# A change to a kernel

A Trainium2 kernel in raw Bass. Each change is traced through the code before it is run; then its result is given, and at the end why.

## The inputs

From the reference program:

~~~python
D_MODEL = 1024
BATCH = 1
SEQ = 512
DEPTH = 2
DEC_BATCH = 8
DEC_SEQ = 8
PAST_LEN = 512
PAGE_SIZE = 128
HEAD_DIM = 64
ML_HEADS = 4
RW_HEADS = 4
NSA_HEADS = 8
NSA_KV_HEADS = 2
NSA_GROUP = NSA_HEADS // NSA_KV_HEADS
ML_WIDTH = ML_HEADS * HEAD_DIM
RW_WIDTH = RW_HEADS * HEAD_DIM
NSA_WIDTH = NSA_HEADS * HEAD_DIM
KV_WIDTH = NSA_KV_HEADS * HEAD_DIM
MIX_WIDTH = ML_WIDTH + RW_WIDTH + NSA_WIDTH
ML_CHUNK = 64
ML_CONV = 4
ML_NORM_EPS = 1e-6
RW_LORA_W = 64
RW_LORA_A = 64
RW_LORA_G = 128
RW_GN_EPS = 64e-5
CMP_LEN = 32
CMP_STRIDE = 16
CMP_HID = 128
SEL_BLOCK = 64
SEL_TOPN = 8
WINDOW = 512
Q_BLOCK = 64
ROPE_THETA = 10000.0
D_FF = 2816
N_EXPERTS = 8
TOP_K = 2
D_EXP = 1408
RMS_EPS = 1e-6
NEG = -1e30
SEL_NEG = -1e9
FORCE_BONUS = 1e3
ML_COLS = 4 * ML_WIDTH + 2 * ML_HEADS
RW_COLS = 3 * RW_WIDTH + RW_LORA_W + RW_LORA_A + RW_LORA_G
NSA_COLS = NSA_WIDTH + 6 * KV_WIDTH + 3 * NSA_HEADS
N_IN = ML_COLS + RW_COLS + NSA_COLS
~~~

The reference program's inputs, by name, type and shape:

~~~text
x_prompt: float32 [1, 512, 1024]
x_sample: float32 [8, 8, 1024]
cache_nsa_kv: float32 [2, 40, 128, 4, 2, 64]
cache_win_kv: float32 [2, 8, 512, 2, 2, 64]
state_mlstm_C: float32 [2, 8, 4, 64, 64]
state_mlstm_n: float32 [2, 8, 4, 64]
state_mlstm_m: float32 [2, 8, 4]
state_mlstm_conv: float32 [2, 8, 3, 512]
state_rwkv_S: float32 [2, 8, 4, 64, 64]
state_rwkv_shift: float32 [2, 8, 1024]
page_table: int32 [8, 4]
norm_mix_w: float32 [2, 1024]
w_in: float32 [2, 1024, 3360]
ml_conv_w: float32 [2, 4, 512]
ml_conv_b: float32 [2, 512]
ml_b_i: float32 [2, 4]
ml_b_f: float32 [2, 4]
ml_norm_w: float32 [2, 256]
rw_mu: float32 [2, 1024]
rw_w0: float32 [2, 256]
rw_w2: float32 [2, 64, 256]
rw_a0: float32 [2, 256]
rw_a2: float32 [2, 64, 256]
rw_g2: float32 [2, 128, 256]
rw_k_k: float32 [2, 256]
rw_k_a: float32 [2, 256]
rw_r_k: float32 [2, 4, 64]
rw_ln_w: float32 [2, 256]
rw_ln_b: float32 [2, 256]
nsa_cmp_pos: float32 [2, 2, 32, 64]
nsa_cmp_w1: float32 [2, 2, 2048, 128]
nsa_cmp_w2: float32 [2, 2, 128, 64]
w_out: float32 [2, 1024, 1024]
norm_ffn_w: float32 [2, 1024]
ffn_w1: float32 [1, 1024, 2816]
ffn_w3: float32 [1, 1024, 2816]
ffn_w2: float32 [1, 2816, 1024]
moe_router: float32 [1, 1024, 8]
moe_w1: float32 [1, 8, 1024, 1408]
moe_w3: float32 [1, 8, 1024, 1408]
moe_w2: float32 [1, 8, 1408, 1024]
norm_final_w: float32 [1024]
~~~

## The kernel

This version passes the check below. Parts that the changes do not touch are left out, as marked.

~~~python
from contextlib import ExitStack
import numpy as np
# ... lines 3 to 8 stand in the diff
AX = mybir.AxisListType
P = 128
D = 1024
KD = D // P
SEQ = 512
NB = 8
TS = 8
NS_TOK = NB * TS
T = SEQ + NS_TOK
PT = SEQ // P
TILES = [(i * P, P) for i in range(PT)] + [(SEQ, NS_TOK)]
DEPTH = 2
PAST = 512
PAGES = PAST // P
HD = 64
CMP = 31
# ... lines 25 to 27 left out
FC = 11
# ... lines 29 to 33 left out
NCH = 27
_v = {}
_n = 0
for _name, _w in (("nmix", 8), ("nffn", 8), ("convw", 16), ("convb", 4), ("mu", 8), ("w0", 2), ("a0", 2),
# ... lines 38 to 43 left out
def tables():
# ... lines 45 to 56 left out
    half = HD // 2
# ... lines 58 to 61 left out
    up = i[:, None] <= i[None, :]
# ... lines 63 to 107 left out
def table_layout():
    at, col = {}, 0
    for k, v in tables().items():
        at[k] = (col, v.shape[0], v.shape[1])
        col += v.shape[1]
    return at, col
TAB, TAB_W = table_layout()
# ... lines 115 to 117 left out
class Chain:
    def __init__(self, eng, sem):
        self.eng, self.sem, self.n = eng, sem, 0
    def __call__(self, ins, *signals):
        self.n += 1
        ins.then_inc(self.sem, 1)
        self.eng.wait_ge(self.sem, self.n)
        for s in signals:
            self.eng.sem_inc(s, 1)
class Space:
    def __init__(self, buf, start, end):
        self.buf, self.at, self.end = buf, start, end
    def take(self, *dims):
        n = int(np.prod(dims))
        assert self.at + n <= self.end, (self.at, n, self.end)
        v = self.buf[:, self.at:self.at + n]
        self.at += n
        if len(dims) == 2:
            v = v.rearrange("p (a b) -> p a b", b=dims[1])
        elif len(dims) == 3:
            v = v.rearrange("p (a b c) -> p a b c", b=dims[1], c=dims[2])
        elif len(dims) == 4:
            v = v.rearrange("p (a b c d) -> p a b c d", b=dims[1], c=dims[2], d=dims[3])
        return v
def build(nc, A):
    with ExitStack() as ctx:
        sems = {}
        FIRST = ("mix_norm", "proj_", "w_in_", "conv_", "shift_", "f_", "exp_args", "m_rows", "rows_", "m_out", "ml_",
                 "rw_", "hn_")
        SECOND = ("cmp_", "rope_", "at_", "sa_", "cw", "pages_", "qpages_", "qwin", "wo_", "w_out_", "ffn_norm", "rt_")
        shared, used = [], {True: 0, False: 0}
        def S(name):
            if name not in sems:
                part = name.startswith(FIRST)
                if part or name.startswith(SECOND):
                    if used[part] == len(shared):
                        shared.append(ctx.enter_context(nc.semaphore(f"part_{len(shared)}")))
                    sems[name] = shared[used[part]]
                    used[part] += 1
                else:
                    sems[name] = ctx.enter_context(nc.semaphore(name))
# ... lines 159 to 181 stand in the diff
        vec = sm.take(NV)
        state_in = sm.take(ST_W)
        state_out = sm.take(OUT_W)
        m0_in = sm.take(NB)
        nfin = sm.take(8)
# ... lines 187 to 191 left out
        router = sm.take(8, 8)
# ... lines 193 to 203 left out
        def V(name, k=0, lo=0, hi=P):
            c = VEC[name] + k
            return vec[lo:hi, c:c + 1]
# ... lines 207 to 218 stand in the diff
            return pad[:, c, h + SEQ:].rearrange("p (b t) -> p b t", t=h + TS)[:, :, j:j + n]
        sp2 = Space(arena, 0, ARENA)
        R = sp2.take(12, T)
# ... lines 222 to 234 left out
        sp3 = Space(arena, 0, ARENA)
# ... lines 236 to 254 left out
        Dt = cols_buf[:, 2560:3072]
# ... lines 256 to 258 left out
        kmask = cols_buf[:, 2048:2560].rearrange("p (b t) -> p b t", b=NB)
        rmask = Nb.rearrange("p (b t) -> p b t", b=NB)
        umask = cols_buf[:, 0:1024].rearrange("p (b c) -> p b c", b=NB)
        vmask = cols_buf[:, 1024:2048].rearrange("p (b c) -> p b c", b=NB)
        hsq = tk_flat[:, 0:2560].rearrange("p (g d) -> p g d", d=HD)
        def kr(j, i, which, n, lo=0, hi=P):
            o = 2 * TILES[i][0] + which * n
            return KR[lo:hi, j, o:o + n]
        sp4 = Space(arena, 0, ARENA)
# ... lines 268 to 278 left out
        sp5 = Space(arena, 0, 9 * 1024 + 4096)
        skq = sp5.take(4, 512)
        wkq = sp5.take(4, 512)
        svq = sp5.take(4, PAGES, P)
        wvq = sp5.take(4, 4, P)
        Sb = sp5.take(2, T)
# ... lines 285 to 347 stand in the diff
                    a(nc.scalar.copy(pad_p(qkpad, c, 3, 3), bank(b)))
                    a(nc.scalar.copy(pad_s(qkpad, c, 3, 3), s64), S("proj_out"))
                elif 8 <= c < 16:
                    a(nc.scalar.copy(pad_p(rwpad, c - 8, 1, 1), bank(b)))
                    a(nc.scalar.copy(pad_s(rwpad, c - 8, 1, 1), s64), S("proj_out"))
                elif c == CGATE:
                    a(nc.scalar.activation(cols[:, c, 0:SEQ], bank(b), ACT.Identity, bias=V("gb")))
                    a(nc.scalar.activation(cols[:, c, SEQ:T], bank(b + 1, 64), ACT.Identity, bias=V("gb")), S("proj_out"))
                else:
                    a(nc.scalar.copy(cols[:, c, 0:SEQ], bank(b)))
                    a(nc.scalar.copy(cols[:, c, SEQ:T], bank(b + 1, 64)), S("proj_out"))
            nc.scalar.wait_ge(S("conv_done"), 4)
            for c in range(4):
                a(nc.scalar.activation(cols[:, c, :], cols[:, c, :], ACT.Silu))
# ... lines 362 to 518 left out
        def ml_act(a):
            ac = nc.scalar
            for i, (t0, n) in enumerate(TILES):
# ... lines 522 to 527 left out
                ac.sem_inc(S("ml_D"), 1)
                if i < 4:
                    ac.wait_ge(S("ml_h"), i + 1)
        def ml_dve(v):
# ... lines 532 to 551 left out
            for i, (t0, n) in enumerate(TILES):
# ... lines 553 to 565 left out
                num = ps_buf[0:n, 3, 0:260].rearrange("p (h d) -> p h d", h=4)
# ... lines 567 to 579 left out
                else:
# ... lines 581 to 589 left out
                    ve.sem_inc(S("ml_final"), 1)
# ... lines 591 to 632 left out
        def rwprep_act(a):
# ... lines 634 to 650 left out
            ac.sem_inc(S("rw_g_out"), 1)
# ... lines 652 to 657 left out
            ac.sem_inc(S("rw_kk_len"), 1)
# ... lines 659 to 664 left out
        def rwprep_dve(v):
# ... lines 666 to 682 left out
            ve.sem_inc(S("rw_rk"), 1)
# ... lines 684 to 692 left out
            ve.sem_inc(S("rw_cum"), 1)
# ... lines 694 to 814 left out
        def rw_dve(v):
# ... lines 816 to 818 left out
            for i, (t0, n) in enumerate(TILES):
# ... lines 820 to 842 left out
                ve.sem_inc(S("rw_inv"), 1)
# ... lines 844 to 867 left out
                else:
                    for j in range(2):
# ... lines 870 to 874 left out
                        ve.sem_inc(S("rw_umask"), 1)
# ... lines 876 to 881 left out
                    ve.sem_inc(S("rw_final"), 1)
# ... lines 883 to 921 left out
        def cmp_pe():
# ... lines 923 to 942 left out
            for j in range(2):
                pe.wait_ge(S("cw1_in"), 16 * (j + 1))
                if j == 0:
                    for b in range(NB):
                        pe.wait_ge(S(f"pages_{b}"), 16 * PAGES)
# ... lines 948 to 972 left out
        def cmp_dve(v):
            ve = nc.vector
            for r_, (c, q) in enumerate(ROPED):
                ve.wait_ge(S("rope_rot"), r_ + 1)
                b = 2 * (r_ % 2)
                dst = cols[:, c, :] if q is None else qrot[:, q, :]
# ... lines 979 to 988 left out
            for w, src in ((0, None), (1, qrot)):
                for i in range(4):
                    s_ = cols[:, CNQ + i, SEQ:T] if src is None else qrot[:, i, SEQ:T]
                    dst = qrs[:, w, :].rearrange("p (b i t) -> p b i t", i=4, t=TS)[:, :, i, :]
# ... lines 993 to 1015 left out
        def at_pe():
            pe = nc.tensor
            def scores(u):
                i, h, g, br = UNITS[u]
                lo, t0, n = 64 * g, P * i, width(u)
# ... lines 1021 to 1031 left out
                pe.matmul(ps_buf[:, u % 2, n - m:n], ident, mask, start=False, stop=True).then_inc(S("at_scores"), 1)
# ... lines 1033 to 1088 left out
        def at_dve(v):
            ve = nc.vector
            for s_ in range(NU + 2):
# ... lines 1092 to 1097 left out
                if 1 <= s_ <= NU:
# ... lines 1099 to 1107 left out
                    else:
                        ve.sem_inc(S("at_ready"), 1)
# ... lines 1110 to 1126 left out
        def sa_pe():
            pe = nc.tensor
            for u, (q, g) in enumerate(SU):
                lo = 64 * g
                qc = slice(128 * q, 128 * q + 128)
                if g == 0:
                    for b in range(4):
                        pe.wait_ge(S(f"qpages_{b}"), 16 * (2 * PAGES) * (q + 1))
# ... lines 1135 to 1142 left out
                pe.transpose(ps_buf[0:CMP, 2, 0:P], Sb[:, 0, 0:CMP], ident).then_inc(S("sa_T"), 1)
# ... lines 1144 to 1147 left out
                pe.matmul(bank(5, 9), PTb[0:CMP, 0, 0, :], tb("ov"), start=True, stop=True).then_inc(S("sa_pv"), 1)
                pe.wait_ge(S("sa_imp1"), u + 1)
                pe.matmul(bank(5, 9), tb("same"), impz, start=True, stop=True).then_inc(S("sa_imp"), 1)
                for br in (1, 2):
# ... lines 1152 to 1162 left out
                    pe.transpose(ps_buf[0:64, 3, 0:P], Sb[:, 0, SEQ:T], ident).then_inc(S("sa_T"), 1)
# ... lines 1164 to 1175 left out
        def sa_act(a):
            ac = nc.scalar
            for u in range(4):
                for br in range(3):
                    n = CMP if br == 0 else T
                    ac.wait_ge(S("sa_max"), 3 * u + br + 1)
                    src = bank(0, CMP) if br == 0 else Sb[:, 0, :]
# ... lines 1183 to 1190 left out
        def sa_dve(v):
# ... lines 1192 to 1194 left out
            for u, (q, g) in enumerate(SU):
                for br in range(3):
                    ve.wait_ge(S("sa_scores"), 3 * u + br + 1)
                    if br == 0:
                        src = bank(0, CMP)
                    else:
                        src = Sb[:, 0, :]
# ... lines 1202 to 1208 left out
                        v(ve.tensor_tensor(Sb[:, 0, SEQ:T], bank(1, 64), tb("newm")[:, 64 * q:64 * q + 64], ALU.add))
                    v(ve.tensor_reduce(st[:, 0:1], src, AX.X, ALU.max))
                    v(ve.tensor_scalar(st[:, 1:2], st[:, 0:1], -SCALE, None, ALU.mult), S("sa_max"))
                    ve.wait_ge(S("sa_exp"), 3 * u + br + 1)
                    v(ve.reciprocal(st[:, 3:4], st[:, 2:3]))
# ... lines 1214 to 1219 left out
                    if br == 0:
# ... lines 1221 to 1226 left out
                        v(ve.tensor_tensor(iw[:, 0:6], iw[:, 0:6], tb("rank")[:, 0:6], ALU.mult))
                        v(ve.tensor_reduce(iw[:, 6:7], iw[:, 0:6], AX.X, ALU.max))
                        v(ve.tensor_scalar(kbias[:, 1:7], tb("rank")[:, 0:6], iw[:, 6:7], NEG, ALU.is_equal, ALU.mult))
                        ve.sem_inc(S("sa_acc"), 1)
# ... lines 1231 to 1234 left out
            for q in range(2):
                for h in range(4):
                    v(ve.tensor_copy(hmix[:, 4 + h, SEQ + 32 * q:SEQ + 32 * q + 32].rearrange("p (b t) -> p b t", t=TS),
# ... lines 1238 to 1259 stand in the diff
                v(ve.tensor_tensor(x[:, c, 0:SEQ], x[:, c, 0:SEQ], bank(b), ALU.add))
                v(ve.tensor_tensor(x[:, c, SEQ:T], x[:, c, SEQ:T], bank(b + 1, 64), ALU.add), S("wo_out"))
        def rt_pe():
            pe = nc.tensor
# ... lines 1264 to 1285 stand in the diff
            a(ac.activation(lw[:, 7, 0:5], lw[:, 7, 0:5], ACT.Exp), S("rt_exp"))
        def rt_dve(v):
            ve = nc.vector
            def g5(k):
                return lw[:, k, :].rearrange("p (i e) -> p i e", i=5)
            def spread5(ap):
                return ap.unsqueeze(2).to_broadcast([P, 5, 8])
# ... lines 1293 to 1297 left out
            rank = tb("rrank").rearrange("p (i e) -> p i e", i=5)
# ... lines 1299 to 1306 left out
            v(ve.tensor_tensor(lw[:, 7, 0:5], m[1], m[0], ALU.subtract), S("rt_diff"))
            ve.wait_ge(S("rt_exp"), 1)
            v(ve.tensor_scalar(lw[:, 5, 0:5], lw[:, 7, 0:5], 1.0, None, ALU.add))
            v(ve.reciprocal(lw[:, 5, 0:5], lw[:, 5, 0:5]))
# ... lines 1311 to 1314 left out
            v(ve.tensor_scalar(lw[:, 0, :], lw[:, 0, :], -1.0, V("flag"), ALU.add, ALU.mult))
            v(ve.tensor_scalar(lw[:, 0, :], lw[:, 0, :], 1.0, None, ALU.add), S("rt_comb"))
# ... lines 1317 to 1398 stand in the diff
                m = k
                while m + 1 < len(own) and own[m + 1] == own[m] + 1:
                    m += 1
# ... lines 1402 to 1408 stand in the diff
            return 2 + 6 * l
        with nc.Block() as block:
            @block.vector
            def _(eng):
                v = Chain(eng, S("dve_chain"))
# ... lines 1414 to 1419 stand in the diff
                    proj_dve(v)
                    meet(eng, "dve")
                    rows_dve(v)
                    ml_dve(v)
                    eng.wait_ge(S("ml_outs"), 48)
                    meet(eng, "dve")
                    rwprep_dve(v)
                    rw_dve(v)
                    hn_dve(v)
                    eng.wait_ge(S("rw_outs"), 32)
                    iteration_ends(eng, "half")
                    cmp_dve(v)
                    meet(eng, "dve")
                    at_dve(v)
                    meet(eng, "dve")
                    sa_dve(v)
                    meet(eng, "dve")
# ... lines 1437 to 1451 stand in the diff
                eng.wait_ge(S("g_in"), 80)
                with eng.Fori(0, DEPTH) as l:
                    eng.wait_ge(S("small_in"), 48)
                    norm_act(a, "mix_norm", rstd)
                    proj_act(a)
                    meet(eng, "act")
                    rows_act(a)
                    ml_act(a)
                    meet(eng, "act")
                    rwprep_act(a)
                    hn_act(a)
                    iteration_ends(eng, "half")
                    cmp_act(a)
                    meet(eng, "act")
                    at_act(a)
# ... lines 1467 to 1485 stand in the diff
                    meet(eng, "pe")
                    ml_pe()
                    meet(eng, "pe")
                    rwprep_pe()
                    rw_pe()
                    hn_pe()
                    iteration_ends(eng, "half")
                    cmp_pe()
                    meet(eng, "pe")
                    at_pe()
                    meet(eng, "pe")
                    sa_pe()
                    meet(eng, "pe")
                    wo_pe()
                    meet(eng, "pe")
                    norm_pe("ffn_norm")
# ... lines 1502 to 1509 stand in the diff
            def _(eng):
                eng.dma_start(tab[:, :], A["tab"]).then_inc(S("g_in"), 16)
                eng.dma_start(x, A["x"]).then_inc(S("g_in"), 16)
                eng.dma_start(router, A["router"]).then_inc(S("g_in"), 16)
# ... lines 1514 to 1519 stand in the diff
                with eng.Fori(0, DEPTH) as l:
                    one = lambda name, k: A[name][bass.ds(k, 1)]
                    def ld(dst, name, k, sem):
                        eng.dma_start(dst, A[name][k]).then_inc(S(sem), 16)
# ... lines 1524 to 1529 left out
                    eng.dma_start(A["o_state"][l], state_out).then_inc(S("state_outs"), 16)
# ... lines 1531 to 1534 left out
                    eng.dma_start(A["o_m"][l], seg12[0:4, 2, :]).then_inc(S("ml_outs"), 16)
                    eng.wait_ge(S("ml_final"), 1)
                    eng.dma_start(A["o_Cp"][l], Cp).then_inc(S("ml_outs"), 16)
                    eng.dma_start(A["o_Cs"][l], Cs.rearrange("p j b c -> p (j b c)")).then_inc(S("ml_outs"), 16)
# ... lines 1539 to 1543 left out
                    eng.dma_start(A["o_Sp"][l], S0).then_inc(S("rw_outs"), 16)
                    eng.dma_start(A["o_Ss"][l], S0s.rearrange("p j b c -> p (j b c)")).then_inc(S("rw_outs"), 16)
                    clear("half")
# ... lines 1547 to 1549 left out
                    for b in range(NB):
                        for c in range(PAGES):
                            k = b * PAGES + c
                            pg = eng.value_load(page_buf[0:1, k:k + 1], min_val=0, max_val=pages - 1)
                            eng.dma_start(ckb[:, b, :, P * c:P * c + P],
                                          A["pages_k"][l * pages + pg][:, 0:2, :]).then_inc(S(f"pages_{b}"), 16)
                    eng.wait_ge(S("rope_out"), 6)
                    eng.dma_start(A["o_kv"][l], cols[:, CCK:CCK + 4, :]).then_inc(S("kv_outs"), 16)
                    eng.dma_start(A["o_wkv"][l], cols[:, CWK:CWK + 2, :]).then_inc(S("kv_outs"), 16)
# ... lines 1559 to 1561 left out
                    for q in range(2):
                        if q:
                            eng.wait_ge(S("sa_unit"), 2)
                        for b in range(4):
                            for c in range(PAGES):
                                k = (4 * q + b) * PAGES + c
                                pg = eng.value_load(page_buf[0:1, k:k + 1], min_val=0, max_val=pages - 1)
                                eng.dma_start(skq[:, b, P * c:P * c + P],
                                              A["pages_k"][l * pages + pg][:, 2, :]).then_inc(S(f"qpages_{b}"), 16)
                                eng.dma_start(svq[:, b, c, :],
                                              A["pages_v"][l * pages + pg]).then_inc(S(f"qpages_{b}"), 16)
                            eng.dma_start(wkq[:, b, :], A["win_k"][l * NB + 4 * q + b]).then_inc(S("qwin"), 16)
                            eng.dma_start(wvq[:, b, :, :],
                                          A["win_v"][l * NB + 4 * q + b].rearrange("(c p) d -> p c d", p=P)).then_inc(S("qwin"), 16)
                    eng.wait_ge(S("phase_ended"), 15)
                    wo_sp(l)
                    eng.wait_ge(S("state_outs"), 16)
# ... lines 1579 to 1588 stand in the diff
ML_W, RW0, NS0 = 1032, 1032, 2056
def in_columns():
# ... lines 1591 to 1602 left out
def pack(inp):
    n = {k: np.asarray(v) for k, v in inp.items()}
    f = np.float32
    o = {}
    at, w = table_layout()
    t = np.zeros((P, w), f)
    for k, a in tables().items():
        c, r, m = at[k]
        t[0:r, c:c + m] = a
    o["tab"] = t
    x = np.concatenate([n["x_prompt"].reshape(SEQ, D), n["x_sample"].reshape(NS_TOK, D)], 0)
# ... lines 1614 to 1616 left out
    cols = np.array(in_columns())
    w_in = np.where(cols >= 0, n["w_in"][:, :, np.maximum(cols, 0)], f(0))
    o["w_in"] = w_in.reshape(DEPTH, KD, P, NCH, P).transpose(0, 3, 2, 1, 4).reshape(DEPTH * NCH, P, KD, P)
# ... lines 1620 to 1622 left out
    o["w_out"] = n["w_out"][:, mix].reshape(DEPTH, KD, P, KD, P).transpose(0, 3, 2, 1, 4).reshape(DEPTH * KD, P, KD, P)
    E1 = FC * P
    def up(dense, moe):
# ... lines 1626 to 1634 stand in the diff
    def put(name, a):
        v[:, :, VEC[name]:VEC[name] + a.shape[-1]] = a
    rwc = rw_columns()
    put("nmix", chans(n["norm_mix_w"]))
    put("nffn", chans(n["norm_ffn_w"]))
# ... lines 1640 to 1717 left out
    return tuple(np.ascontiguousarray(a) for a in out)
def kernel(**inputs):
# ... lines 1720 to 1723 left out
    A = {}
    for name, a in arrays.items():
        A[name] = nc.dram_tensor("d_" + name, a.shape, mybir.dt.from_np(a.dtype), kind="ExternalInput").ap()
    for name, shape in OUTS.items():
        A[name] = nc.dram_tensor("d_" + name, shape, F32, kind="ExternalOutput").ap()
# ... lines 1729 to 1731 left out
~~~

## The check

Each version is built for the chip and then run in the instruction-level simulator with its race detector on. The run must end, and the outputs must be finite and agree with the reference within bounds. A version can fail by a data race, a semaphore race, a deadlock, NaN or inf, wrong values, a read of memory that it has not written, or a refusal by the build. The simulator fills memory that was never written with NaN and refuses most reads of bytes that still belong to an earlier tile.

## Change 1, to the kernel above

~~~diff
--- before.py
+++ after.py
@@ -3,6 +3,7 @@
 import concourse.bass as bass
 from concourse import mybir
 F32 = mybir.dt.float32
+F32R = mybir.dt.float32r
 I32 = mybir.dt.int32
 ALU = mybir.AluOpType
 ACT = mybir.ActivationFunctionType
@@ -159,23 +160,41 @@
             return sems[name]
         def sb(name, cols):
             return ctx.enter_context(nc.sbuf_tensor(name, [P, cols], F32))
-        tab = sb("tab", TAB_W)
-        x_buf = sb("x_buf", KD * T)
-        n_buf = sb("n_buf", KD * T)
-        cols_buf = sb("cols_buf", NCH * T)
-        small = sb("small", 1400)
-        h_buf = sb("h_buf", 5 * 2 * 256)
         ARENA = 21000
-        arena = sb("arena", ARENA)
-        page_buf = ctx.enter_context(nc.sbuf_tensor("page_buf", [1, NB * PAGES], I32))
+        place, at_ = {}, 2560 // 4
+        for name, n_ in (("tab", TAB_W), ("x", KD * T), ("n", KD * T), ("cols", NCH * T), ("small", 1400),
+                         ("h", 5 * 2 * 256), ("arena", ARENA), ("page", NB * PAGES)):
+            place[name] = at_
+            at_ += -(-n_ // 8) * 8
+        def put_at(name, n_, at, dt=F32, rows=P):
+            return nc.alloc_sbuf_tensor_at(name, [rows, n_], dt, offset=4 * at)
+        tab = put_at("tab", TAB_W, place["tab"])
+        x_buf = put_at("x_buf", KD * T, place["x"])
+        n_buf = put_at("n_buf", KD * T, place["n"])
+        cols_buf = put_at("cols_buf", NCH * T, place["cols"])
+        small = put_at("small", 1400, place["small"])
+        h_buf = put_at("h_buf", 5 * 2 * 256, place["h"])
+        arena = put_at("arena", ARENA, place["arena"])
+        page_buf = put_at("page_buf", NB * PAGES, place["page"], I32, 1)
+        UNIT = FC * P
+        XL_AT = ARENA - KD * T
+        xh_buf = put_at("xh_buf", KD * T, place["n"], F32R)
+        xl_buf = put_at("xl_buf", KD * T, place["arena"] + XL_AT, F32R)
+        whl_buf = put_at("whl_buf", 6 * UNIT, place["arena"] + 3 * UNIT, F32R)
+        hh_buf = put_at("hh_buf", FC * T, place["cols"], F32R)
+        hl_buf = put_at("hl_buf", FC * T, place["cols"] + FC * T, F32R)
+        split_buf = put_at("split_buf", 2 * T, place["h"], F32R)
         ps_buf = ctx.enter_context(nc.psum_tensor("ps_buf", [P, 8, 512], F32))
         def tb(name, rows=None, lo=0):
             c, r, w = TAB[name]
             return tab[lo:(rows or r), c:c + w]
         ident = tb("ident")
         x = x_buf[:, :].rearrange("p (k t) -> p k t", t=T)
-        xn = n_buf[:, :].rearrange("p (k t) -> p k t", t=T)
-        hmix = xn
+        hmix = n_buf[:, :].rearrange("p (k t) -> p k t", t=T)
+        XH = xh_buf[:, :].rearrange("p (k t) -> p k t", t=T)
+        XL = xl_buf[:, :].rearrange("p (k t) -> p k t", t=T)
+        HH = hh_buf[:, :].rearrange("p (k t) -> p k t", t=T)
+        HL = hl_buf[:, :].rearrange("p (k t) -> p k t", t=T)
         cols = cols_buf[:, :].rearrange("p (k t) -> p k t", t=T)
         HB = h_buf[:, :].rearrange("p (m i c) -> p m i c", m=2, i=5)
         sm = Space(small, 0, 1400)
@@ -207,12 +226,14 @@
         def bank(i, n=512, rows=P):
             return ps_buf[0:rows, i, 0:n]
         sync = nc.sync
-        WR = 4
-        sp1 = Space(arena, 0, ARENA)
-        wring = sp1.take(WR, KD, P)
+        hsp = Space(h_buf, 0, 2560)
+        rstd = hsp.take(T)
+        ntmp = hsp.take(3, T)
+        squares = cols_buf[:, 0:KD * T].rearrange("p (k t) -> p k t", t=T)
+        split_v = split_buf[:, :].rearrange("p (k t) -> p k t", t=T)
+        sp1 = Space(arena, 3 * UNIT + 2 * 2 * KD * P, XL_AT)
         qkpad = sp1.take(4, 3 + SEQ + NB * 11)
         rwpad = sp1.take(8, 1 + SEQ + NB * 9)
-        rstd = sp1.take(T)
         def pad_p(pad, c, h, j, n=SEQ):
             return pad[:, c, j:j + n]
         def pad_s(pad, c, h, j, n=TS):
@@ -285,63 +306,104 @@
         PTb = sp5.take(2, 5, P)
         oacc = sp5.take(4, 4, P)
         qrot = Space(cols_buf, 0, 4 * T).take(4, T)
-        sp6 = Space(arena, 0, ARENA)
-        w13 = sp6.take(2, 2, KD, P)
-        w2r = sp6.take(3, FC, P)
-        comb = sp6.take(8, T)
+        sp6 = Space(arena, 9 * UNIT, XL_AT)
         sg = sp6.take(2, T)
+        combE = sp6.take(T)
+        cTe = sp6.take(T)
+        cT = sp6.take(T)
         lg = sp6.take(5, 8)
         lw = sp6.take(8, 40)
-        cT = sp6.take(T)
-        rstd2 = sp6.take(T)
-        woring = Space(arena, 0, ARENA).take(2, KD, P)
-        hff = Space(cols_buf, 0, FC * T).take(FC, T)
+        htmp = Space(cols_buf, 2 * FC * T, NCH * T).take(2, T)
+        def raw(slot, nk):
+            return arena[:, slot * UNIT:slot * UNIT + nk * P]
+        def part(slot, which, nk, size=UNIT):
+            a = (2 * slot + which) * size
+            return whl_buf[:, a:a + nk * P]
+        def split_hi(a, slot, rslot, nk, size, *sig):
+            a(nc.scalar.copy(part(slot, 0, nk, size), raw(rslot, nk)), *sig)
+        def split_lo(g, slot, rslot, nk, size, *sig):
+            g(nc.gpsimd.tensor_tensor(part(slot, 1, nk, size), raw(rslot, nk), part(slot, 0, nk, size).bitcast(F32),
+                                      ALU.subtract), *sig)
+        def unit_products(slot, nk, size, xh, xl, o512, o64, before=None):
+            pe = nc.tensor
+            wh = part(slot, 0, nk, size).rearrange("p (k c) -> p k c", c=P)
+            wl = part(slot, 1, nk, size).rearrange("p (k c) -> p k c", c=P)
+            for k in range(nk):
+                if before:
+                    before(k)
+                for n_, (w, m) in enumerate(((wh, xh), (wh, xl), (wl, xh))):
+                    f_, l_ = k == 0 and n_ == 0, k == nk - 1 and n_ == 2
+                    pe.matmul(o512, w[:, k, :], m[:, k, 0:SEQ], start=f_, stop=l_)
+                    last = pe.matmul(o64, w[:, k, :], m[:, k, SEQ:T], start=f_, stop=l_)
+            return last
         meets = {"pe": 0, "act": 0, "dve": 0}
         def meet(eng, who):
             eng.drain().then_inc(S("phase_ended"), 1)
             meets[who] += 1
             eng.wait_ge(S("phase_ended"), 3 * meets[who])
-        def norm_act(a, tag, rs):
+        def norm_act(a, tag, rs, final=False):
+            ac = nc.scalar
             for k in range(KD):
-                a(nc.scalar.activation(xn[:, k, :], x[:, k, :], ACT.Square), S(tag + "_squares"))
-            nc.scalar.wait_ge(S(tag + "_mean"), 1)
-            a(nc.scalar.activation(rs, rs, ACT.Sqrt), S(tag + "_root"))
+                a(ac.activation(squares[:, k, :], x[:, k, :], ACT.Square), S(tag + "_squares"))
+            ac.wait_ge(S(tag + "_mean"), 1)
+            a(ac.activation(rs, rs, ACT.Sqrt), S(tag + "_root"))
+            if not final:
+                for k in range(KD):
+                    ac.wait_ge(S(tag + "_scaled"), k + 1)
+                    a(ac.copy(XH[:, k, :], ntmp[:, k % 3, :]), S(tag + "_hi"))
         def norm_pe(tag):
             for k in range(KD):
                 nc.tensor.wait_ge(S(tag + "_squares"), k + 1)
-                nc.tensor.matmul(bank(0), tb("ones"), xn[:, k, 0:SEQ], start=k == 0, stop=k == KD - 1)
-                last = nc.tensor.matmul(bank(1, 64), tb("ones"), xn[:, k, SEQ:T], start=k == 0, stop=k == KD - 1)
+                nc.tensor.matmul(bank(0), tb("ones"), squares[:, k, 0:SEQ], start=k == 0, stop=k == KD - 1)
+                last = nc.tensor.matmul(bank(1, 64), tb("ones"), squares[:, k, SEQ:T], start=k == 0, stop=k == KD - 1)
             last.then_inc(S(tag + "_sum"), 1)
-        def norm_dve(v, tag, rs, w):
-            nc.vector.wait_ge(S(tag + "_sum"), 1)
-            v(nc.vector.tensor_scalar(rs[:, 0:SEQ], bank(0), 1.0 / D, 1e-6, ALU.mult, ALU.add))
-            v(nc.vector.tensor_scalar(rs[:, SEQ:T], bank(1, 64), 1.0 / D, 1e-6, ALU.mult, ALU.add), S(tag + "_mean"))
-            nc.vector.wait_ge(S(tag + "_root"), 1)
-            v(nc.vector.reciprocal(rs, rs))
-            for k in range(KD):
-                v(nc.vector.scalar_tensor_tensor(xn[:, k, :], x[:, k, :], w(k), rs, ALU.mult, ALU.mult),
-                  S(tag + "_done"))
+        def norm_dve(v, tag, rs, w, final=False):
+            ve = nc.vector
+            ve.wait_ge(S(tag + "_sum"), 1)
+            v(ve.tensor_scalar(rs[:, 0:SEQ], bank(0), 1.0 / D, 1e-6, ALU.mult, ALU.add))
+            v(ve.tensor_scalar(rs[:, SEQ:T], bank(1, 64), 1.0 / D, 1e-6, ALU.mult, ALU.add), S(tag + "_mean"))
+            ve.wait_ge(S(tag + "_root"), 1)
+            v(ve.reciprocal(rs, rs))
+            for k in range(KD + 1):
+                if k < KD:
+                    dst = hmix[:, k, :] if final else ntmp[:, k % 3, :]
+                    v(ve.scalar_tensor_tensor(dst, x[:, k, :], w(k), rs, ALU.mult, ALU.mult),
+                      S(tag + ("_done" if final else "_scaled")))
+                if k and not final:
+                    ve.wait_ge(S(tag + "_hi"), k)
+                    v(ve.tensor_tensor(XL[:, k - 1, :], ntmp[:, (k - 1) % 3, :], XH[:, k - 1, :].bitcast(F32), ALU.subtract),
+                      S(tag + "_done"))
         def proj_sp(l):
             for c in range(NCH):
-                if c >= WR:
-                    sync.wait_ge(S("proj_done"), c - WR + 1)
-                sync.dma_start(wring[:, c % WR], A["w_in"][l * NCH + c]).then_inc(S(f"w_in_{c % WR}"), 16)
+                if c >= 3:
+                    sync.wait_ge(S("proj_split"), c - 2)
+                sync.dma_start(raw(c % 3, KD), A["w_in"][l * NCH + c].rearrange("p k c -> p (k c)"))\
+                    .then_inc(S(f"w_in_{c % 3}"), 16)
+        def proj_hi(a, c):
+            nc.scalar.wait_ge(S(f"w_in_{c % 3}"), 16 * (c // 3 + 1))
+            if c >= 2:
+                nc.scalar.wait_ge(S("proj_done"), c - 1)
+            split_hi(a, c % 2, c % 3, KD, KD * P, S("proj_hi"))
+        def proj_pool(g):
+            for c in range(NCH):
+                nc.gpsimd.wait_ge(S("proj_hi"), c + 1)
+                split_lo(g, c % 2, c % 3, KD, KD * P, S("proj_split"))
         def proj_pe():
             for c in range(NCH):
-                if c == 0:
-                    nc.tensor.wait_ge(S("mix_norm_done"), KD)
-                nc.tensor.wait_ge(S(f"w_in_{c % WR}"), 16 * (c // WR + 1))
+                nc.tensor.wait_ge(S("proj_split"), c + 1)
                 if c >= 3:
                     nc.tensor.wait_ge(S("proj_out"), c - 2)
                 b = 2 + 2 * (c % 3)
-                for k in range(KD):
-                    nc.tensor.matmul(bank(b), wring[:, c % WR, k, :], xn[:, k, 0:SEQ], start=k == 0, stop=k == KD - 1)
-                    last = nc.tensor.matmul(bank(b + 1, 64), wring[:, c % WR, k, :], xn[:, k, SEQ:T],
-                                            start=k == 0, stop=k == KD - 1)
-                last.then_inc(S("proj_done"), 1)
+                unit_products(c % 2, KD, KD * P, XH, XL, bank(b), bank(b + 1, 64),
+                              (lambda k: nc.tensor.wait_ge(S("mix_norm_done"), k + 1)) if c == 0 else None)\
+                    .then_inc(S("proj_done"), 1)
         def proj_act(a):
+            for c in range(2):
+                proj_hi(a, c)
             for c in range(NCH):
                 nc.scalar.wait_ge(S("proj_done"), c + 1)
+                if c + 2 < NCH:
+                    proj_hi(a, c + 2)
                 b = 2 + 2 * (c % 3)
                 s64 = bank(b + 1, 64).rearrange("p (b t) -> p b t", t=TS)
                 if c < 4:
@@ -1238,22 +1300,43 @@
                                      ps_buf[:, 6, P * q:P * q + P].rearrange("p (b i t) -> p b i t", i=4, t=TS)[:, :, h, :]))
         def wo_sp(l):
             for c in range(KD):
-                if c >= 2:
-                    sync.wait_ge(S("wo_done"), c - 1)
-                sync.dma_start(woring[:, c % 2], A["w_out"][l * KD + c]).then_inc(S(f"w_out_{c % 2}"), 16)
+                if c >= 3:
+                    sync.wait_ge(S("wo_split"), c - 2)
+                sync.dma_start(raw(c % 3, KD), A["w_out"][l * KD + c].rearrange("p k c -> p (k c)"))\
+                    .then_inc(S(f"w_out_{c % 3}"), 16)
+        def wo_act(a):
+            for k in range(KD):
+                if k >= 2:
+                    nc.scalar.wait_ge(S("wo_x"), k - 1)
+                a(nc.scalar.copy(split_v[:, k % 2, :], hmix[:, k, :]), S("wo_x_hi"))
+                if k < 3:
+                    wo_hi(a, k)
+            for c in range(3, KD):
+                wo_hi(a, c)
+        def wo_hi(a, c):
+            nc.scalar.wait_ge(S(f"w_out_{c % 3}"), 16 * (c // 3 + 1))
+            if c >= 3:
+                nc.scalar.wait_ge(S("wo_done"), c - 2)
+            split_hi(a, c % 3, c % 3, KD, UNIT, S("wo_hi"))
+        def wo_pool(g):
+            for c in range(KD):
+                nc.gpsimd.wait_ge(S("wo_hi"), c + 1)
+                split_lo(g, c % 3, c % 3, KD, UNIT, S("wo_split"))
         def wo_pe():
-            pe = nc.tensor
             for c in range(KD):
-                pe.wait_ge(S(f"w_out_{c % 2}"), 16 * (c // 2 + 1))
+                nc.tensor.wait_ge(S("wo_split"), c + 1)
                 if c >= 3:
-                    pe.wait_ge(S("wo_out"), c - 2)
+                    nc.tensor.wait_ge(S("wo_out"), c - 2)
                 b = 2 * (c % 3)
-                for k in range(KD):
-                    pe.matmul(bank(b), woring[:, c % 2, k, :], hmix[:, k, 0:SEQ], start=k == 0, stop=k == KD - 1)
-                    last = pe.matmul(bank(b + 1, 64), woring[:, c % 2, k, :], hmix[:, k, SEQ:T], start=k == 0, stop=k == KD - 1)
-                last.then_inc(S("wo_done"), 1)
+                unit_products(c % 3, KD, UNIT, XH, XL, bank(b), bank(b + 1, 64),
+                              (lambda k: nc.tensor.wait_ge(S("wo_x"), k + 1)) if c == 0 else None)\
+                    .then_inc(S("wo_done"), 1)
         def wo_dve(v):
             ve = nc.vector
+            for k in range(KD):
+                ve.wait_ge(S("wo_x_hi"), k + 1)
+                v(ve.tensor_tensor(XL[:, k, :], hmix[:, k, :], split_v[:, k % 2, :].bitcast(F32), ALU.subtract))
+                v(ve.tensor_copy(XH[:, k, :], split_v[:, k % 2, :].bitcast(F32)), S("wo_x"))
             for c in range(KD):
                 ve.wait_ge(S("wo_done"), c + 1)
                 b = 2 * (c % 3)
@@ -1264,22 +1347,15 @@
             pe.wait_ge(S("ffn_norm_done"), KD)
             for i, (t0, n) in enumerate(TILES):
                 for k in range(KD):
-                    last = pe.matmul(ps_buf[0:n, 2, 8 * i:8 * i + 8], xn[:, k, t0:t0 + n], router[:, k, :], start=k == 0,
-                                     stop=k == KD - 1)
+                    for w, m in ((0, XH), (1, XL)):
+                        last = pe.matmul(ps_buf[0:n, 2, 8 * i:8 * i + 8], m[:, k, t0:t0 + n].bitcast(F32),
+                                         router[:, k, :], start=k == 0 and w == 0, stop=k == KD - 1 and w == 1)
             last.then_inc(S("rt_logits"), 1)
             pe.wait_ge(S("rt_comb"), 1)
             for i, (t0, n) in enumerate(TILES):
                 o = ps_buf[0:8, 3, t0:t0 + n] if i < 4 else ps_buf[0:8, 4, 0:n]
                 last = pe.transpose(o, lw[0:n, 0, 8 * i:8 * i + 8], ident[0:n, 0:n])
             last.then_inc(S("rt_T"), 1)
-            pe.wait_ge(S("rt_cT"), 1)
-            for e in range(8):
-                if e >= 4:
-                    pe.wait_ge(S("rt_spread_out"), e - 3)
-                b = 2 * (e % 4)
-                sel = ident[0:8, e:e + 1].to_broadcast([8, P])
-                pe.matmul(bank(b), sel, cT[0:8, 0:SEQ], start=True, stop=True)
-                pe.matmul(bank(b + 1, 64), sel, cT[0:8, SEQ:T], start=True, stop=True).then_inc(S("rt_spread"), 1)
         def rt_act(a):
             ac = nc.scalar
             ac.wait_ge(S("rt_diff"), 1)
@@ -1317,82 +1393,90 @@
             ve.wait_ge(S("rt_T"), 1)
             v(ve.tensor_copy(cT[0:8, 0:SEQ], ps_buf[0:8, 3, :]))
             v(ve.tensor_copy(cT[0:8, SEQ:T], ps_buf[0:8, 4, 0:64]), S("rt_cT"))
-            for e in range(8):
-                ve.wait_ge(S("rt_spread"), e + 1)
-                b = 2 * (e % 4)
-                v(ve.tensor_copy(comb[:, e, 0:SEQ], bank(b)))
-                v(ve.tensor_copy(comb[:, e, SEQ:T], bank(b + 1, 64)), S("rt_spread_out"))
+        NUN = 2 * FC + KD
+        FREE_RAW, FREE_PARTS, FREE_OUT = 3, 3, 2
+        def nk_of(u):
+            return KD if u < 2 * FC else FC
         def ex_sp(e):
+            for u in range(NUN):
+                sync.wait_ge(S("g_raw_free"), e * NUN + (u + 1))
+                src = A["w13"][e * 2 * FC + u] if u < 2 * FC else A["w2"][e * KD + (u - 2 * FC)]
+                sync.dma_start(raw(u % 3, nk_of(u)), src).then_inc(S(f"g_raw_in_{u % 3}"), 16)
+        def ex_act(a, e):
+            ac = nc.scalar
+            for u in range(NUN):
+                ac.wait_ge(S(f"g_raw_in_{u % 3}"), e * (16 * NUN // 3) + 16 * (u // 3 + 1))
+                ac.wait_ge(S("g_unit_done"), e * NUN + (u + 1))
+                split_hi(a, u % 3, u % 3, nk_of(u), UNIT, S("g_w_hi"))
+                if u >= 4 and u % 2 == 0 and (u - 4) // 2 < FC:
+                    f = (u - 4) // 2
+                    ac.wait_ge(S("g_unit_done"), e * NUN + (2 * f + 1 + FREE_PARTS))
+                    ac.wait_ge(S("g_h"), e * FC + (f + 1))
+                    a(ac.activation(sg[:, f % 2, 0:SEQ], bank(2 * (f % 2)), ACT.Silu))
+                    a(ac.activation(sg[:, f % 2, SEQ:T], up64(f, 0), ACT.Silu), S("g_silu"))
+        def up64(f, w):
+            c = (2 * (f % 2) + w) * 64
+            return ps_buf[:, 6, c:c + 64]
+        def ex_pool(g, e):
+            for u in range(NUN):
+                nc.gpsimd.wait_ge(S("g_w_hi"), e * NUN + (u + 1))
+                split_lo(g, u % 3, u % 3, nk_of(u), UNIT, S("g_w_ready"), S("g_raw_free"))
+        def ex_pe(e):
+            pe = nc.tensor
+            for u in range(NUN):
+                pe.wait_ge(S("g_w_ready"), e * NUN + (u + 1))
+                if u < 2 * FC:
+                    f, w = u // 2, u % 2
+                    if f >= 2 and w == 0:
+                        pe.wait_ge(S("g_h"), e * FC + (f - 1 + 2))
+                    unit_products(u % 3, KD, UNIT, XH, XL, bank(2 * (f % 2) + w), up64(f, w))\
+                        .then_inc(S("g_unit_done"), 1)
+                    if u == 1:
+                        pe.wait_ge(S("g_gate_row"), e + 1)
+                        pe.matmul(bank(5), tb("ones")[0:8, :], cTe[0:8, 0:SEQ], start=True, stop=True)
+                        pe.matmul(ps_buf[:, 7, 128:192], tb("ones")[0:8, :], cTe[0:8, SEQ:T], start=True,
+                                  stop=True).then_inc(S("g_gate"), 1)
+                else:
+                    c = u - 2 * FC
+                    pe.wait_ge(S("g_out_free"), e * KD + (c + 1))
+                    before = None
+                    if c == 0:
+                        def before(k):
+                            if k in (0, FC - 1):
+                                pe.wait_ge(S("g_h"), e * FC + ((FC - 1 if k == 0 else FC) + 2))
+                    unit_products(u % 3, FC, UNIT, HH, HL, bank(4 + c % 2), ps_buf[:, 7, 64 * (c % 2):64 * (c % 2) + 64],
+                                  before).then_inc(S("g_unit_done"), 1)
+        def ex_dve(v, e, le):
+            ve = nc.vector
+            v(ve.tensor_scalar(cTe[0:8, :], cT[0:8, :], ident[0:8, bass.ds(le, 1)], None, ALU.mult), S("g_gate_row"))
+            ve.wait_ge(S("g_gate"), e + 1)
+            v(ve.tensor_copy(combE[:, 0:SEQ], bank(5)))
+            v(ve.tensor_copy(combE[:, SEQ:T], ps_buf[:, 7, 128:192]))
             for f in range(FC):
-                if f >= 2:
-                    sync.wait_ge(S("ex_up"), f - 1)
-                sync.dma_start(w13[:, f % 2], A["w13"][e * FC + f]).then_inc(S(f"w13_in_{f % 2}"), 16)
-                if f < 3:
-                    sync.dma_start(w2r[:, f], A["w2"][e * KD + f]).then_inc(S(f"w2_in_{f}"), 16)
-            for c in range(3, KD):
-                sync.wait_ge(S("ex_down"), c - 2)
-                sync.dma_start(w2r[:, c % 3], A["w2"][e * KD + c]).then_inc(S(f"w2_in_{c % 3}"), 16)
-        def ex_pe():
-            pe = nc.tensor
-            for f in range(FC):
-                pe.wait_ge(S(f"w13_in_{f % 2}"), 16 * (f // 2 + 1))
-                if f >= 2:
-                    pe.wait_ge(S("ex_h"), f - 1)
-                for w in range(2):
-                    b = 4 * (f % 2) + 2 * w
-                    for k in range(KD):
-                        pe.matmul(bank(b), w13[:, f % 2, w, k, :], xn[:, k, 0:SEQ], start=k == 0, stop=k == KD - 1)
-                        last = pe.matmul(bank(b + 1, 64), w13[:, f % 2, w, k, :], xn[:, k, SEQ:T], start=k == 0,
-                                         stop=k == KD - 1)
-                last.then_inc(S("ex_up"), 1)
+                ve.wait_ge(S("g_silu"), e * FC + (f + 1))
+                ve.wait_ge(S("g_unit_done"), e * NUN + (2 * f + 2 + FREE_PARTS))
+                h = htmp[:, f % 2, :]
+                v(ve.tensor_tensor(h[:, 0:SEQ], sg[:, f % 2, 0:SEQ], bank(2 * (f % 2) + 1), ALU.mult))
+                v(ve.tensor_tensor(h[:, SEQ:T], sg[:, f % 2, SEQ:T], up64(f, 1), ALU.mult))
+                v(ve.tensor_tensor(h, h, combE, ALU.mult))
+                v(ve.tensor_copy(HH[:, f, :], h))
+                v(ve.tensor_tensor(HL[:, f, :], h, HH[:, f, :].bitcast(F32), ALU.subtract), S("g_h"))
             for c in range(KD):
-                pe.wait_ge(S(f"w2_in_{c % 3}"), 16 * (c // 3 + 1))
-                if c == 0:
-                    pe.wait_ge(S("ex_h"), FC)
-                if c >= 3:
-                    pe.wait_ge(S("ex_out"), c - 2)
-                b = 2 * (c % 3)
-                for k in range(FC):
-                    pe.matmul(bank(b), w2r[:, c % 3, k, :], hff[:, k, 0:SEQ], start=k == 0, stop=k == FC - 1)
-                    last = pe.matmul(bank(b + 1, 64), w2r[:, c % 3, k, :], hff[:, k, SEQ:T], start=k == 0, stop=k == FC - 1)
-                last.then_inc(S("ex_down"), 1)
-        def ex_act(a):
-            ac = nc.scalar
-            for f in range(FC):
-                ac.wait_ge(S("ex_up"), f + 1)
-                if f >= 2:
-                    ac.wait_ge(S("ex_h"), f - 1)
-                b = 4 * (f % 2)
-                a(ac.activation(sg[:, f % 2, 0:SEQ], bank(b), ACT.Silu))
-                a(ac.activation(sg[:, f % 2, SEQ:T], bank(b + 1, 64), ACT.Silu), S("ex_silu"))
-        def ex_dve(v, e):
-            ve = nc.vector
-            for f in range(FC):
-                ve.wait_ge(S("ex_silu"), f + 1)
-                b = 4 * (f % 2) + 2
-                v(ve.tensor_tensor(hff[:, f, 0:SEQ], sg[:, f % 2, 0:SEQ], bank(b), ALU.mult))
-                v(ve.tensor_tensor(hff[:, f, SEQ:T], sg[:, f % 2, SEQ:T], bank(b + 1, 64), ALU.mult))
-                v(ve.tensor_tensor(hff[:, f, :], hff[:, f, :], comb[:, bass.ds(e, 1), :].rearrange("p a t -> p (a t)"),
-                                   ALU.mult), S("ex_h"))
-            for c in range(KD):
-                ve.wait_ge(S("ex_down"), c + 1)
-                b = 2 * (c % 3)
-                v(ve.tensor_tensor(x[:, c, 0:SEQ], x[:, c, 0:SEQ], bank(b), ALU.add))
-                v(ve.tensor_tensor(x[:, c, SEQ:T], x[:, c, SEQ:T], bank(b + 1, 64), ALU.add), S("ex_out"))
+                ve.wait_ge(S("g_unit_done"), e * NUN + (2 * FC + c + 1 + FREE_PARTS))
+                v(ve.tensor_tensor(x[:, c, 0:SEQ], x[:, c, 0:SEQ], bank(4 + c % 2), ALU.add))
+                v(ve.tensor_tensor(x[:, c, SEQ:T], x[:, c, SEQ:T], ps_buf[:, 7, 64 * (c % 2):64 * (c % 2) + 64], ALU.add),
+                  S("g_out_free"))
         def iteration_ends(eng, tag):
             eng.drain().then_inc(S(tag + "_arrived"), 1)
             eng.wait_ge(S(tag + "_go"), 1)
             eng.sem_inc(S(tag + "_left"), 1)
-        def is_expert(name):
-            return name.startswith(("ex_", "w13_in", "w2_in"))
         def clear(tag):
-            sync.wait_ge(S(tag + "_arrived"), 3)
+            sync.wait_ge(S(tag + "_arrived"), 4)
             S(tag + "_go"), S(tag + "_left")
             if tag == "half":
                 own = {s.num for s in shared}
             else:
-                own = {s.num for n, s in sems.items() if not n.startswith(("g_", "layer_", "expert_", "half_"))
-                       and is_expert(n) == (tag == "expert")}
+                own = {s.num for n, s in sems.items() if not n.startswith(("g_", "layer_", "half_"))}
             own = sorted(own | {S(tag + "_arrived").num})
             k = 0
             while k < len(own):
@@ -1402,7 +1486,7 @@
                 sync.sem_clear(range(own[k], own[m] + 1))
                 k = m + 1
             sync.sem_inc(S(tag + "_go"), 1)
-            sync.wait_ge(S(tag + "_left"), 3)
+            sync.wait_ge(S(tag + "_left"), 4)
             for n in ("_go", "_left"):
                 sync.sem_clear(S(tag + n))
         def experts(l):
@@ -1414,6 +1498,8 @@
                 eng.wait_ge(S("g_in"), 80)
                 v0 = Chain(eng, S("g_chain_dve"))
                 v0(nc.vector.memset(gates, 0.0))
+                eng.sem_inc(S("g_out_free"), FREE_OUT)
+                eng.sem_inc(S("g_h"), 2)
                 with eng.Fori(0, DEPTH) as l:
                     eng.wait_ge(S("small_in"), 48)
                     norm_dve(v, "mix_norm", rstd, lambda k: V("nmix", k))
@@ -1437,15 +1523,14 @@
                     wo_dve(v)
                     eng.wait_ge(S("kv_outs"), 32)
                     meet(eng, "dve")
-                    norm_dve(v, "ffn_norm", rstd2, lambda k: V("nffn", k))
+                    norm_dve(v, "ffn_norm", rstd, lambda k: V("nffn", k))
                     rt_dve(v)
                     meet(eng, "dve")
                     with eng.Fori(0, experts(l)) as e:
-                        ve_ = Chain(eng, S("ex_chain_dve"))
-                        ex_dve(ve_, e)
-                        iteration_ends(eng, "expert")
+                        ex_dve(Chain(eng, S("g_chain_ex_dve")), e + 2 * l, e)
+                        eng.sem_clear(S("g_chain_ex_dve"))
                     iteration_ends(eng, "layer")
-                norm_dve(v0, "g_fin", rstd, lambda k: nfin[:, k:k + 1])
+                norm_dve(v0, "g_fin", rstd, lambda k: nfin[:, k:k + 1], final=True)
             @block.scalar
             def _(eng):
                 a = Chain(eng, S("act_chain"))
@@ -1467,19 +1552,31 @@
                     meet(eng, "act")
                     sa_act(a)
                     meet(eng, "act")
+                    wo_act(a)
                     meet(eng, "act")
-                    norm_act(a, "ffn_norm", rstd2)
+                    norm_act(a, "ffn_norm", rstd)
                     rt_act(a)
                     meet(eng, "act")
                     with eng.Fori(0, experts(l)) as e:
-                        ae = Chain(eng, S("ex_chain_act"))
-                        ex_act(ae)
-                        iteration_ends(eng, "expert")
+                        ex_act(Chain(eng, S("g_chain_ex_act")), e + 2 * l)
+                        eng.sem_clear(S("g_chain_ex_act"))
                     iteration_ends(eng, "layer")
-                norm_act(Chain(eng, S("g_chain_act")), "g_fin", rstd)
+                norm_act(Chain(eng, S("g_chain_act")), "g_fin", rstd, final=True)
+            @block.gpsimd
+            def _(eng):
+                g = Chain(eng, S("pool_chain"))
+                with eng.Fori(0, DEPTH) as l:
+                    proj_pool(g)
+                    iteration_ends(eng, "half")
+                    wo_pool(g)
+                    with eng.Fori(0, experts(l)) as e:
+                        ex_pool(Chain(eng, S("g_chain_ex_pool")), e + 2 * l)
+                        eng.sem_clear(S("g_chain_ex_pool"))
+                    iteration_ends(eng, "layer")
             @block.tensor
             def _(eng):
                 eng.wait_ge(S("g_in"), 80)
+                eng.sem_inc(S("g_unit_done"), FREE_PARTS)
                 with eng.Fori(0, DEPTH) as l:
                     norm_pe("mix_norm")
                     proj_pe()
@@ -1502,8 +1599,7 @@
                     rt_pe()
                     meet(eng, "pe")
                     with eng.Fori(0, experts(l)) as e:
-                        ex_pe()
-                        iteration_ends(eng, "expert")
+                        ex_pe(e + 2 * l)
                     iteration_ends(eng, "layer")
                 norm_pe("g_fin")
             @block.sync
@@ -1514,6 +1610,7 @@
                 eng.dma_start(nfin, A["nfin"]).then_inc(S("g_in"), 16)
                 eng.dma_start(page_buf[:, :], A["pages"]).then_inc(S("g_in"), 16)
                 eng.wait_ge(S("g_in"), 80)
+                eng.sem_inc(S("g_raw_free"), FREE_RAW)
                 for l in range(DEPTH):
                     for b in range(NB):
                         eng.dma_start(A["o_win"][l, b, 0:PAST - TS], A["win"][l, b, TS:PAST]).then_inc(S("g_win"), 16)
@@ -1579,10 +1676,9 @@
                     eng.wait_ge(S("phase_ended"), 21)
                     with eng.Fori(0, experts(l)) as e:
                         ex_sp(e + 2 * l)
-                        clear("expert")
                     clear("layer")
                 eng.wait_ge(S("g_fin_done"), KD)
-                eng.dma_start(A["o_y"], xn).then_inc(S("g_y"), 16)
+                eng.dma_start(A["o_y"], hmix).then_inc(S("g_y"), 16)
                 eng.wait_ge(S("g_y"), 16)
                 eng.wait_ge(S("g_win"), 16 * DEPTH * NB)
             return len(sems)
@@ -1626,9 +1722,9 @@
         d = dense[0].reshape(D, 2, E1).transpose(1, 0, 2)
         a = np.concatenate([d, moe[0]], 0)
         return a.reshape(10, KD, P, FC, P).transpose(0, 3, 2, 1, 4)
-    o["w13"] = np.stack([up(n["ffn_w1"], n["moe_w1"]), up(n["ffn_w3"], n["moe_w3"])], 3).reshape(10 * FC, P, 2, KD, P)
+    o["w13"] = np.stack([up(n["ffn_w1"], n["moe_w1"]), up(n["ffn_w3"], n["moe_w3"])], 2).reshape(20 * FC, P, KD * P)
     w2 = np.concatenate([n["ffn_w2"][0].reshape(2, E1, D), n["moe_w2"][0]], 0)
-    o["w2"] = w2.reshape(10, FC, P, KD, P).transpose(0, 3, 2, 1, 4).reshape(10 * KD, P, FC, P)
+    o["w2"] = w2.reshape(10, FC, P, KD, P).transpose(0, 3, 2, 1, 4).reshape(10 * KD, P, FC * P)
     o["router"] = n["moe_router"][0].reshape(KD, P, 8).transpose(1, 0, 2)
     o["nfin"] = chans(n["norm_final_w"])
     v = np.zeros((DEPTH, P, NV), f)
~~~

### Trace

1. Hunks in order.
- SBUF tensors move to fixed offsets from byte 2560. New F32R aliases: `xh_buf` over `n_buf`, `xl_buf` and `whl_buf` in `arena`, `hh_buf`/`hl_buf` over `cols_buf`, `split_buf` over `h_buf`.
- `rstd`, `ntmp` move to `h_buf`; `squares` to `cols_buf`; `sp1` starts at 8320.
- Norm, proj and wo use a hi/lo split (ACT copy, GpSimd subtract, three products per k); new semaphores `_scaled`, `_hi`, `proj_hi`, `proj_split`, `wo_x`, `wo_x_hi`, `wo_hi`, `wo_split`.
- The router reads XH and XL; the spread matmuls and `comb` go.
- The expert loop runs on cumulative `g_*` semaphores; `clear("expert")` goes; banks 0-3, 6 (up), 4, 5, 7 (down, gate).
- `clear` counts 4 engines; a GpSimd block is added; `pack` reshapes `w13`, `w2`.

2. Space. T=576, UNIT=1408, XL_AT=21000−4608=16392. `sp1`: 8320+4·603+8·585=15412 ≤ 16392. Proj parts end at 4224+4·1024=8320, where `sp1` begins. `whl_buf` ends at 12672, the start of `sp6`, which needs 1152+1728+40+320=3240, ending at 15912. `hsp` takes 2304 of 2560; `htmp` 1152 of 2880. TAB_W is left out, so the SBUF total cannot be formed. The Trainium skill does not say whether a fixed offset of 2560 is free.

3. Operands. ACT, DVE and GpSimd write F32R SBUF, 4-byte aligned; GpSimd touches only `arena`/`whl_buf`, never PSUM. The router matmul bitcasts XH/XL to F32 against F32 `router`. The Trainium skill does not say how mixed aliases are checked.

4. Norm. Is `ntmp[k%3]` rewritten at k=3 before ACT read slot 0? At loop trip 1 DVE ran `wait_ge(tag_hi, 1)`, and at trip 2 `_hi ≥ 2`; both precede. `squares` in `cols_buf`: norm_pe reads finish before `_sum`, which precedes `_done`, which gates the first proj product. Ordered.

5. Proj. DMA c=3 waits `proj_split ≥ 1`: pool's read of raw 0 is done, and ACT's read came before through `proj_hi`. `proj_hi(c=2)` waits `proj_done ≥ 1`, freeing part slot 0. Last: c=26 waits `w_in_2 ≥ 144`, nine DMAs. The counts match.

6. Wo. `split_v[k%2]` at k=2 waits `wo_x ≥ 1`. XH[k] overwrites `hmix[k]` after DVE's own read and after `wo_x_hi ≥ k+1`. Pool's `wo_pool` is gated by `wo_hi`, issued after the meet. `wo_sp` follows `phase_ended ≥ 15`. Closed by those waits.

7. Expert counts. NUN=30; each raw slot gets 10 DMAs, 160 per expert, equal to `16*NUN//3`. `g_unit_done` starts at 3: ACT at u waits `e·30+u+1`, so unit u−3 is done. Silu of f waits `2f+1+3`, so units 0..2f are done: unit 2f (w=0) is done, unit 2f+1 is not required. DVE waits `2f+2+3`. `g_h` starts at 2; PE at f≥2, w=0 waits `f+1`, so f−2 is finished on DVE. e is global (0,1 then 2..9), so the sums carry over. No cycle: Silu f=0 at ACT's u=4 follows a split needing unit 1; the gate needs only DVE's first instruction.

8. Bank 6 accumulation. `up64(f,w)` gives columns 0-63, 64-127, 128-191, 192-255 of one bank. The Trainium skill, "TensorE: Matmul & The Clock Gate", states matmuls start and end in program order, so each group is complete before the next `start` clears the bits. Data survive; values are not damaged by this.

9. Bank 6 across engines. Is anything keeping readers of bank 6 apart from PE writes there? Trip e=0, f=0: ACT at u=4 waits `g_unit_done ≥ 5` (units 0 and 1 done), splits, waits `≥ 4` and `g_h ≥ 1` (both met), then runs `activation(sg[:, 0, SEQ:T], up64(0, 0), Silu)`, reading bank 6 columns 0-63 on 128 partitions. PE unit 2 (f=1, w=0) waits only `g_w_ready ≥ 3`, as `f >= 2` is false, and writes `up64(1,0)`, bank 6 columns 128-191; unit 3 writes 192-255. ACT has no wait on units 2 or 3 before the Silu, and PE has no wait on `g_silu`. DVE's read of `up64(0,1)` waits `g_unit_done ≥ 5` and `g_silu ≥ 1`, equally unordered against units 2 and 3. The Trainium skill, "PSUM — Partial Sum Buffer", states that two engines in one bank and quadrant collide even at disjoint columns, and that guarding must be by bank. The old code gave each 64-wide output its own bank, `bank(b + 1, 64)`. The pattern repeats for every f: Silu f needs only unit 2f+1 (through the split at u=2f+4), while PE runs 2f+2 and 2f+3.

10. Bank 7 and gate. The gate writes columns 128-191 after unit 1; DVE copies after `g_gate`; PE next writes bank 7 at c=0 after `g_h` waits. Down unit c=1 writes columns 64-127 after `g_out_free ≥ 2`, met by the preset, while DVE reads columns 0-63 for c=0 after `g_unit_done ≥ 26`. The same unordered bank sharing, later. Next expert: the gate overwrites bank 5 after `g_gate_row ≥ e+1`, which DVE raises after its c=7 read; ordered. Unit 0 of the next expert into bank 0 follows the `g_h` wait at k=10.

11. Other places. HH[f] rewritten in the next expert after `g_unit_done` past the previous down units. Raw slots at expert start: `phase_ended ≥ 21` precedes `ex_sp`. Chain clears: `eng.sem_clear(g_chain_ex_*)` follows that engine's own `wait_ge(sem, n)` at the full count; no other engine uses it. In `clear`, 4 arrivals and 4 leaves match four engines. Pool's `pool_chain` keeps counting across "half" (not shared) and is cleared at "layer". Router logits: partitions 64-127 of tile 4 are handled in lines left out.

12. Weighing. Semaphore counts, slots and values close through norm, proj and wo. The build points (offsets, F32R) are undecided by the printed lines. The first fault shown is step 9: ACT reading bank 6 with no ordering against PE's writes to bank 6, in layer 0, expert 0, on every schedule; step 10 follows. Byte ranges are disjoint, so the outcome rests on the detector working per bank, as the check's wording suggests. Forecast: a PSUM bank conflict.

Verdict before the run: it fails with a data race (chance of passing: 22 in 100).

### Result

The version failed with a data race.

~~~text
PsumBankConflict: PSUM bank conflict (core 0): Activation READ(ps_buf) and the earlier PE WRITE(ps_buf) both use PSUM bank 6, partitions 0-31, and nothing orders them: the earlier instruction is PE instruction #3826 and engine Activation is only synchronized with PE instructions through #3794.
Prior Instruction I-11280 :  PE Matmult out=[dt.float32@ps_buf_set+3200:[[4096, 128], [1, 64]]] in=[dt.float32r@xh_buf_57_set+2816:[[4608, 128], [1, 64]], dt.float32r@whl_buf_59_set+7552:[[8448, 128], [1, 128]]] start_tensor_calc=False stop_tensor_calc=False tile_size=(128, 128) tile_position=(0, 0) 
Current Instruction I-5932 : ACT Activation wait:S[g_chain_ex_act]>=6 out=[dt.float32@arena_55_set+13184:[[21000, 128], [1, 64]]] in=[dt.float32@ps_buf_set+3072:[[4096, 128], [1, 64]], 0, 1, 0] func=ActivationFunctionType.Silu  update:S[g_chain_ex_act]++1
~~~

## Trying a fix

Step 9 found it: the message's ACT read at ps_buf+3072 is `up64(0, 0)`, and PE write #3826 at +3200 is `up64(1, 0)`, both bank 6. Each parity of `f` needs its own bank; the gate and down tails that shared bank 7 (step 10) move too.

~~~diff
--- before.py
+++ after.py
@@ -1416,6 +1416,5 @@
                     a(ac.activation(sg[:, f % 2, SEQ:T], up64(f, 0), ACT.Silu), S("g_silu"))
         def up64(f, w):
-            c = (2 * (f % 2) + w) * 64
-            return ps_buf[:, 6, c:c + 64]
+            return ps_buf[:, 6 + f % 2, 64 * w:64 * w + 64]
         def ex_pool(g, e):
             for u in range(NUN):
@@ -1435,5 +1434,5 @@
                         pe.wait_ge(S("g_gate_row"), e + 1)
                         pe.matmul(bank(5), tb("ones")[0:8, :], cTe[0:8, 0:SEQ], start=True, stop=True)
-                        pe.matmul(ps_buf[:, 7, 128:192], tb("ones")[0:8, :], cTe[0:8, SEQ:T], start=True,
+                        pe.matmul(bank(4, 64), tb("ones")[0:8, :], cTe[0:8, SEQ:T], start=True,
                                   stop=True).then_inc(S("g_gate"), 1)
                 else:
@@ -1445,5 +1444,5 @@
                             if k in (0, FC - 1):
                                 pe.wait_ge(S("g_h"), e * FC + ((FC - 1 if k == 0 else FC) + 2))
-                    unit_products(u % 3, FC, UNIT, HH, HL, bank(4 + c % 2), ps_buf[:, 7, 64 * (c % 2):64 * (c % 2) + 64],
+                    unit_products(u % 3, FC, UNIT, HH, HL, bank(4 + c % 2), bank(2 + c % 2, 64),
                                   before).then_inc(S("g_unit_done"), 1)
         def ex_dve(v, e, le):
@@ -1452,5 +1451,5 @@
             ve.wait_ge(S("g_gate"), e + 1)
             v(ve.tensor_copy(combE[:, 0:SEQ], bank(5)))
-            v(ve.tensor_copy(combE[:, SEQ:T], ps_buf[:, 7, 128:192]))
+            v(ve.tensor_copy(combE[:, SEQ:T], bank(4, 64)))
             for f in range(FC):
                 ve.wait_ge(S("g_silu"), e * FC + (f + 1))
@@ -1465,5 +1464,5 @@
                 ve.wait_ge(S("g_unit_done"), e * NUN + (2 * FC + c + 1 + FREE_PARTS))
                 v(ve.tensor_tensor(x[:, c, 0:SEQ], x[:, c, 0:SEQ], bank(4 + c % 2), ALU.add))
-                v(ve.tensor_tensor(x[:, c, SEQ:T], x[:, c, SEQ:T], ps_buf[:, 7, 64 * (c % 2):64 * (c % 2) + 64], ALU.add),
+                v(ve.tensor_tensor(x[:, c, SEQ:T], x[:, c, SEQ:T], bank(2 + c % 2, 64), ALU.add),
                   S("g_out_free"))
         def iteration_ends(eng, tag):
~~~

Bank 6 or 7 is rewritten only at f+2, behind `g_h`. Down tails in banks 2 and 3 start after f=9 is consumed; the next expert writes banks 2, 3 and 7 only after `g_gate_row`, which follows DVE's c=7 reads. Bank 4 is idle during the gate. Counts and SBUF are unchanged. The risk is a later fault in the expert loop or second layer that the first stop hid, or F32R values outside the bounds. Chance of passing: 82 in 100.

The patched version passed the check.

The run confirms the layout in the simulator; it was not run on a chip. The patch cures the fault: no wait is added, and both parities of `f` still overlap. "only at f+2, behind `g_h`" is too narrow: the next expert's f=0 rewrites bank 6 behind the k=10 `g_h` wait, and its f=1 rewrites bank 7 behind `g_gate_row`. The down and gate hunks were not tested alone.

## Why change 1 failed

The rule, in the message and in the Trainium skill, "PSUM — Partial Sum Buffer": two engines may not use one bank and quadrant at once, even at disjoint columns. Before the change each 64-column up output had its own `bank(b + 1, 64)`, and the `ex_h` wait ordered its reuse within an expert. On a chip, such accesses raise `PSUM_COLLISION` where they overlap in time, and reads can return wrong data.

The trace in hindsight. The forecast was right, and step 9 decided it. Three details are false on recount, and none touched the outcome. Step 1 gives the hi/lo subtract to GpSimd throughout, but `norm_dve` does it on DVE, and so does `wo_dve` for the activations; GpSimd does it for the weights only. Step 9 says the pattern repeats for every f, but at f=10 units 22 and 23 are down units, which write banks 4, 5 and 7 and not bank 6. Step 12 says that the check's wording suggests a detector working per bank, but that wording names only a race detector and no banks. The first result settles the doubts left in steps 2, 3 and 12: the build accepted offset 2560 and the F32R operands, the simulated run reached the expert loop, and the detector reports two engines in one PSUM bank and quadrant even at disjoint columns. The router's tile-4 partitions, left open in step 11, caused no failure in the patched version. Step 10's bank 7 conflict was never shown by a run, since the first stop came before it and the patched version separates those outputs.

To carry over. When a change packs several matmul outputs into column ranges of one PSUM bank, check that each ACT or DVE access to that bank, read or write, is ordered against every access by another engine to the same bank and quadrant, not only against the PE write to its own columns.
